# A change to a kernel

A Trainium2 kernel in raw Bass. Each change is traced through the code before it is run; then its result is given, and at the end why.

## The inputs

From the reference program:

~~~python
D_MODEL = 1024
BATCH = 1
SEQ = 512
DEPTH = 1
HEAD_DIM = 64
GROUP_WIDTH = D_MODEL // 4
MIX_WIDTH = 4 * GROUP_WIDTH
N_GROUP_HEADS = GROUP_WIDTH // HEAD_DIM
SHORT_CONV_K = 3
DSWA_CONFIGS = ((128, 1), (512, 4), (2048, 16))
POOL_WINDOWS = (2, 4, 8, 16)
POOL_GROUP = GROUP_WIDTH // len(POOL_WINDOWS)
ROPE_THETA = 500000.0
ROPE_DIM = HEAD_DIM // 4
Q_BLOCK = 128
MEM_LEN = 256
XA_HEADS = 4
XA_HEAD_DIM = D_MODEL // XA_HEADS
D_FF = ((8 * D_MODEL // 3 + 127) // 128) * 128
FFN_CONV_K = 3
RMS_EPS = 1e-6
NEG_INF = -1e30
FORGET_BIAS_INIT = 3.0
N_IN = 3 * GROUP_WIDTH + 3 * GROUP_WIDTH + 3 * GROUP_WIDTH + N_GROUP_HEADS + GROUP_WIDTH
DEPTH_2 = 2
N_A = DEPTH_2 // 2
N_B = DEPTH_2 - N_A
CHUNK = 128
D_GATE = D_MODEL
N_GROUPS = 8
GROUP_DIM = D_GATE // N_GROUPS
N_HEADS = 8
V_DIM = 2 * HEAD_DIM
QK_WIDTH = N_HEADS * 2 * HEAD_DIM
V_WIDTH = N_HEADS * V_DIM
D_FF_2 = int(math.ceil(8 * D_MODEL / 3 / 256) * 256)
EPS = 1e-6
_drawn_inputs = setup_inputs
def setup_inputs(seed=0):
    out = dict(first_inputs(seed))
    for name, value in second_inputs(seed + 1).items():
        if name != "x":
            out[name + "_2"] = value
    return out
def setup_inputs(seed=0):
    import zlib
    import numpy as np
    out = dict(_drawn_inputs(seed))
    spreads = {}
    factors = {'b_forget': 64.0,
     'pool_scale': 5.366,
     'g_xa': 8.0,
     'g_mem': 8.0,
     'g_ffn': 3.279,
     'b_norm_2': 3.349,
     'b_lambda_2': 5.808,
     'b_subln_2': 3.457}
    for name, (base, spread) in spreads.items():
        noise = np.random.default_rng([zlib.crc32(name.encode()), seed]).standard_normal(out[name].shape)
        drawn = base * np.exp(spread * noise) if base else spread * noise
        out[name] = __import__('jax').numpy.asarray(drawn.astype(out[name].dtype))
    for name, factor in factors.items():
        out[name] = (out[name] * factor).astype(out[name].dtype)
    return out
~~~

## The kernel

This version passes the check below. Parts that the changes do not touch are left out, as marked.

~~~python
import math
from contextlib import ExitStack
import numpy as np
import concourse.bass as bass
from concourse import mybir
F32 = mybir.dt.float32
F32R = mybir.dt.float32r
I32 = mybir.dt.int32
ALU = mybir.AluOpType
ACT = mybir.ActivationFunctionType
AX = mybir.AxisListType
P = 128
D = 1024
S = 512
KC = D // P
M = 256
MB = M // P
TB = S // P
HD = 64
FF = 2816
FC = FF // P
# ... lines 22 to 32 left out
ROPE_DIM = HD // 4
# ... lines 34 to 56 left out
def stored(u):
# ... lines 58 to 71 left out
CAT = {}
# ... lines 73 to 83 left out
def bass_two_blocks(nc, weights, x_cols, mem_cols, positions, params, consts, dil_table, head_rows, alibi_table, head_picks,
# ... lines 85 to 88 left out
    def stage(name, *signals):
        return {s: sem(f"{name}_{s}") for s in signals}
# ... lines 91 to 99 left out
    with ctx:
# ... lines 101 to 109 left out
        r_rows = sb("r_rows", [P, TB])
        rms_rows = sb("rms_rows", [P, TB])
# ... lines 112 to 118 left out
        r_cols = sb("r_cols", [P, S])
        squares = sb("squares", [P, 2, S])
        square_sum = sb("square_sum", [P, S])
# ... lines 122 to 137 left out
        memory = dict(
            sq=sb("mem_sq", [P, 2, M], F32, m_ctx), acc=sb("mem_acc", [P, M], F32, m_ctx),
            diagonal=sb("mem_diagonal", [P, M], F32, m_ctx), rms_rows=sb("mem_rms_rows", [P, MB], F32, m_ctx),
            r_cols=sb("mem_r_cols", [P, M], F32, m_ctx), r_rows=sb("mem_r_rows", [P, MB], F32, m_ctx))
# ... lines 142 to 185 left out
        xa.update(q=sb("xa_q", [P, KC, S], F32, c_ctx))
# ... lines 187 to 213 left out
        da["late"] = sb("da_late", [P, KC, S], F32R, late_ctx)
# ... lines 215 to 241 left out
        result = sb("result", [P, KC, S], F32, o_ctx)
        o_ctx.close()
        ps = ctx.enter_context(nc.psum_tensor("ps", [P, 8, S], F32))
        ident = con[:, CAT["ident"]:CAT["ident"] + P]
        ones = con[:, CAT["ones"]:CAT["ones"] + P]
        causal = con[:, CAT["causal"]:CAT["causal"] + P]
        def column(name, c=0, rows=slice(0, P)):
            return par[rows, bass.ds(AT[name] + c, 1)]
# ... lines 250 to 257 left out
        x_ready = sem("x_ready")
        xg_hi_ready = sem("xg_hi_ready")
        xg_ready = sem("xg_ready")
        sq_ready = sem("squares_ready")
        summed = sem("squares_summed")
        sums_ready = sem("square_sums_ready")
        rms_ready = sem("rms_ready")
# ... lines 265 to 268 left out
        w_in = stage("w_in", "evacuated", "v_ready")
        gate = stage("gate", "steps", "abs_exp", "c", "turned", "rows")
        rot = stage("rope", "steps", "trig", "swapped", "prod", "prod_cos", "done")
        small = stage("mixer", "steps", "conv", "pooled", "product", "hi")
        mix_ready = sem("mix_ready")
        a1 = stage("at1", "staged_hi", "staged", "v_staged", "scores", "least", "exps", "inv", "probs", "turned", "pt_hi", "pt",
                   "pv", "out_hi", "bias", "bias_steps")
        a2 = stage("at2", "staged_hi", "staged", "v_staged", "scores", "least", "exps", "inv", "probs", "turned", "pt_hi", "pt",
                   "pv", "out_hi", "out")
        a3 = stage("at3", "staged_hi", "staged", "v_staged", "scores", "least", "exps", "inv", "second", "weighed", "probs",
                   "turned", "pt_hi", "pt", "pv", "out", "bias", "sq", "summed", "rms", "spread", "normed", "out_hi",
                   "out_lo")
        lams = stage("lambda", "dots", "exps_done")
        mem = stage("mem", "hi", "lo", "sq", "summed", "sums", "rms", "r", "k_ready", "values", "v_ready")
        xqs = stage("xq", "ready")
        ffn_stages = {"up": stage("up", "scaled", "tapped", "steps", "gated", "product", "hid_hi", "hid", "zero"),
                      "gu": stage("gu", "scaled", "gated", "product", "hid_hi", "hid")}
        GATED = {"gu0": 0, "gu1": FC}
        a_in = stage("a_in", "scaled", "u", "v", "steps", "v_sq", "std", "normed", "v_hi", "v_lo",
                     "w", "w_hi", "w_lo", "first", "z_done", "z", "product", "hi", "ready")
        kv = stage("kv", "v", "qk", "xb_hi", "xb", "zero")
        proj_sums = sem("residual_sums")
        early = stage("early", "first", "added")
        EARLY = tuple(name for name, _ in UNITS if name.endswith("_early"))
# ... lines 293 to 302 stand in the diff
        IDLE_PRODUCTS = 13
        ROWS = {"mix": 0, "first": 1, "a": 2, "kv": 3}
        MIX_EARLY_BANKS = (3, 2, 4, 5, 4, 5, 4, 5)
        block = ctx.enter_context(nc.Block())
        @block.sync
        def _(sp):
            sp.dma_start(par[:], params).then_inc(loads["input"], 16)
            sp.dma_start(x[:, 0:2, :], x_cols[:, 0:2, :]).then_inc(loads["input"], 16)
            sp.dma_start(w_raw[:, 0, :], weights[0]).then_inc(w_loaded[0], 16)
            sp.dma_start(x[:, 2:KC // 2, :], x_cols[:, 2:KC // 2, :]).then_inc(loads["second"], 16)
            sp.dma_start(x[:, KC // 2:, :], x_cols[:, KC // 2:, :]).then_inc(loads["rest"], 16)
            sp.dma_start(w_raw[:, 1, :], weights[1]).then_inc(w_loaded[1], 16)
            def rows(u):
                sp.wait_ge(w_ready, u - 1)
                sp.dma_start(w_raw[:, u % 2, :], weights[stored(u)]).then_inc(w_loaded[u % 2], 16)
            def rows_of(u0, u1):
# ... lines 319 to 321 left out
                if u1 - u0 >= 4:
                    with sp.Fori(u0 // 2, u1 // 2) as i:
                        for s in range(2):
                            sp.wait_ge(w_ready, i * 2 + (s - 1))
                            sp.dma_start(w_raw[:, s, :], weights[bass.ds(i * 2 + s + stored(u0) - u0, 1), :, :].rearrange("u p n -> p (u n)")
# ... lines 327 to 330 left out
            def last_columns(u1):
                for f in range(LAST):
                    u = u1 - LAST + f
                    sp.wait_ge(w_ready, u - 1)
                    sp.dma_start(w_raw[:, u % 2, :].rearrange("p (k n) -> p k n", k=LAST),
                                 weights[stored(u1 - LAST):stored(u1 - LAST) + LAST, :, 2 * P * f:2 * P * (f + 1)].rearrange("k p n -> p k n")
                                 ).then_inc(w_loaded[u % 2], 16)
            def row_pairs(u0):
                for f in range(LAST):
                    u, k, half = u0 + f, 2 * (f // 2), slice(S * (f % 2), S * (f % 2 + 1))
                    sp.wait_ge(w_ready, u - 1)
                    sp.dma_start(w_raw[:, u % 2, :].rearrange("p (k n) -> p k n", k=2),
                                 weights[stored(u0) + k:stored(u0) + k + 2, :, half].rearrange("k p n -> p k n")
                                 ).then_inc(w_loaded[u % 2], 16)
            done = 2
            for name, n in UNITS:
                if name in RESIDUALS or name in EARLY:
                    rows_of(done, FIRST[name] + n - LAST)
                    if name == "xo_early":
                        row_pairs(FIRST[name])
                    else:
# ... lines 352 to 359 stand in the diff
        def _(pe):
            def product(to, wh, wl, xh, xl, start, stop):
                nc.tensor.matmul(to, wh, xh, start=start, stop=False)
                nc.tensor.matmul(to, wh, xl, start=False, stop=False)
                return nc.tensor.matmul(to, wl, xh, start=False, stop=stop)
            def tile(s, k):
                return w_hi[:, s, k * P:(k + 1) * P], w_lo[:, s, k * P:(k + 1) * P]
            def panel(u, i, to, hi, lo, chunks_ready=None, half_way=None):
# ... lines 368 to 371 left out
                for k in range(KC):
                    if k == KC // 2:
                        if u == 0:
                            pe.wait_ge(w_ready, 1)
                        if half_way is not None:
                            half_way()
                    if chunks_ready is not None:
# ... lines 379 to 382 left out
            def square_sums(norm, bank, rows_bank=None, sums=square_sum):
                pe.wait_ge(summed, KC * (NORM[norm] + 1))
                nc.tensor.matmul(ps[:, bank, :], ones, sums[:], start=True, stop=True).then_inc(sums_ready, 1)
                if rows_bank is not None:
                    for b in range(TB):
                        mm = nc.tensor.matmul(ps[:, rows_bank, b:b + 1], sums[:, b * P:(b + 1) * P],
                                              ones[:, 0:1], start=True, stop=True)
# ... lines 390 to 447 left out
            def hidden(name, norm, st, base):
# ... lines 449 to 454 left out
                pe.wait_ge(st["scaled"], before + 2)
                panel(u0 + 3, None, ps[:, base + 1, :], xg_hi, xg_lo)
                with pe.Fori(1, FC - 1) as i:
                    for s in range(2):
                        pe.wait_ge(st["scaled"], at(before + s + 1, i, 2))
# ... lines 460 to 563 left out
            def memory_half(t):
                m, half = t // 2, t % 2
# ... lines 566 to 570 left out
                        mm = nc.tensor.matmul(ps[:, 5, block_], ones, memory["diagonal"][:, block_], start=True, stop=True)
# ... lines 572 to 727 left out
            def spatial_group(g):
# ... lines 729 to 732 left out
                for b in range(TB):
                    if g == 0:
                        pe.wait_ge(a_in["v_lo"], b + 1)
                    bank, cols = 4 + 2 * (g % 2) + b // 2, b % 2 * 2 * P
# ... lines 737 to 741 left out
            for p in range(2, KC):
                pe.wait_ge(a_in["scaled"], p - 1)
# ... lines 744 to 763 left out
            pe.wait_ge(r_ready, NORM["kv"] + 1)
            pe.wait_ge(rows_ready, ROWS["kv"] + 1)
            pe.wait_ge(x_ready, KC * NORM["kv"])
# ... lines 767 to 792 left out
            def heads_turned(g, bank):
# ... lines 794 to 797 left out
                mm.then_inc(a3["spread"], 1)
            def head_spread(h, bank):
# ... lines 800 to 805 left out
                nc.tensor.matmul(ps[:, bank, :], pick, lo, start=False, stop=True).then_inc(a3["spread"], 1)
# ... lines 807 to 814 left out
            def diff_item(n):
# ... lines 816 to 840 left out
                def weigh(n):
                    s, pair = n // TB, n % TB // 2
# ... lines 843 to 878 left out
                if n in COLUMN_ITEMS:
                    output_column(COLUMN_ITEMS.index(n))
# ... lines 881 to 889 left out
            for h, bank in ((4, 1), (5, 2), (6, 0), (7, 1)):
                if h == 7:
                    pe.wait_ge(a3["normed"], 5)
                head_spread(h, bank)
            output_column(7)
            into_residual("bo", KC, 4, da["xb_hi"], da["xb_lo"], a3["out_lo"], lambda k: k + 1,
                          {0: (a3["pt"], 4 * N_DIFF), 2: (a3["out"], N_DIFF + 1), 3: (early["added"], ADDED["bo_early"] + KC - 1),
                           4: (a3["normed"], N_DIFF), 7: (early["added"], ADDED["bo_early"] + KC)}, LAST)
            st = ffn_stages["gu"]
            hidden("gu1", "ffn1", st, 4)
# ... lines 900 to 912 stand in the diff
                                      start=True, stop=True)
            mm.then_inc(finals["spread"], 1)
        @block.scalar
        def _(act):
            def split(u, i=None):
                if u >= N_UNITS:
                    return
                act.wait_ge(w_loaded[u % 2], at(16 * (u // 2 + 1), i, 16))
                if u >= 2:
                    act.wait_ge(used, at(u - 1, i, 2))
                nc.scalar.activation(w_hi[:, u % 2, :], w_raw[:, u % 2, :], ACT.Copy).then_inc(w_hi_ready, 1)
            def norm_input(norm, gain, finals_only=False, first_split=None):
                n = NORM[norm]
                for c in range(KC):
                    act.wait_ge(x_ready, KC * (n - 1) + c + 1)
                    if not finals_only:
                        nc.scalar.activation(xg_hi[:, c, :], x[:, c, :], ACT.Copy, scale=column(gain, c)).then_inc(xg_hi_ready, 1)
                    k = KC * n + c
                    if first_split is not None and c % 2:
# ... lines 932 to 939 stand in the diff
                    act.wait_ge(a_in["first"], 4)
                    nc.scalar.activation(first["sums"][:], first["sums"][:], ACT.Sqrt, bias=column("eps"), scale=1.0 / D).then_inc(rms_ready, 1)
                    nc.scalar.activation(first["sums_rows"][:], first["sums_rows"][:], ACT.Sqrt, bias=column("eps"),
                                         scale=1.0 / D).then_inc(rows_rms_ready, 1)
                    return
# ... lines 945 to 950 stand in the diff
                if rows_bank is not None:
                    act.wait_ge(rows_sums_ready, ROWS[norm] + 1)
                nc.scalar.activation(square_sum[:], ps[:, bank, :], ACT.Sqrt, bias=column("eps"), scale=1.0 / D).then_inc(rms_ready, 1)
                if rows_bank is not None:
                    if ROWS[norm]:
                        act.wait_ge(rows_ready, ROWS[norm])
                    nc.scalar.activation(rms_rows[:], ps[:, rows_bank, 0:TB], ACT.Sqrt, bias=column("eps"),
                                         scale=1.0 / D).then_inc(rows_rms_ready, 1)
            def into_residual(name, n, norm, gain, done=0):
# ... lines 960 to 970 left out
                norm_input(norm, gain, gain is None, u0 + n - LAST + 2)
            act.wait_ge(small["steps"], 1)
            nc.scalar.activation(rope["win"][:, 0:16], rope["pad"][:, 0:16], ACT.Copy)
            act.wait_ge(loads["input"], 2 * 16)
            u0 = FIRST["w_in"]
            for c in range(KC):
# ... lines 977 to 980 left out
                nc.scalar.activation(xg_hi[:, c, :], x[:, c, :], ACT.Copy, scale=column("g_mix", c)).then_inc(xg_hi_ready, 1)
                if c == 0:
                    act.wait_ge(w_loaded[0], 16)
                    nc.scalar.activation(w_hi[:, 0, 0:S], w_raw[:, 0, 0:S], ACT.Copy).then_inc(first_half, 1)
                if c == 1:
                    nc.scalar.activation(w_hi[:, 0, S:], w_raw[:, 0, S:], ACT.Copy).then_inc(w_hi_ready, 1)
# ... lines 987 to 989 left out
            for c in range(KC):
# ... lines 991 to 994 left out
                nc.scalar.activation(squares[:, c % 2, :], x[:, c, :], ACT.Square).then_inc(sq_ready, 1)
# ... lines 996 to 1007 left out
            nc.scalar.activation(rope["g1"][0:N_FORGET, :], mix["proj"][0:N_FORGET, 0, :], ACT.Abs,
                                 bias=column("b_forget", 0, slice(0, N_FORGET))).then_inc(gate["abs_exp"], 1)
            act.wait_ge(gate["abs_exp"], 1)
            nc.scalar.activation(rope["g2"][0:N_FORGET, :], rope["g1"][0:N_FORGET, :], ACT.Exp, scale=-1.0).then_inc(gate["abs_exp"], 1)
# ... lines 1012 to 1019 left out
            for c in range(GC):
                act.wait_ge(small["conv"], c + 1)
                nc.scalar.activation(mix["hi"][:, c, :], mix["proj"][:, 1 + c, :], ACT.Copy).then_inc(small["hi"], 1)
            for c in range(GC):
                act.wait_ge(small["product"], c + 1)
                nc.scalar.activation(mix["hi"][:, GC + c, :], ps[:, c, :], ACT.Copy, scale=column("pool_scale", c)).then_inc(small["hi"], 1)
# ... lines 1026 to 1028 left out
            nc.scalar.activation(mix["nci"][:].rearrange("p b h -> p (b h)"), ps[:, 2, 0:TB * N_FORGET], ACT.Copy,
                                 scale=-1.0).then_inc(gate["rows"], 1)
            def gate_rows(h):
# ... lines 1032 to 1034 left out
                nc.scalar.activation(mix["proj"][:, 1 + h, :], ps[:, 6 + h % 2, :], ACT.Copy).then_inc(gate["rows"], 1)
# ... lines 1036 to 1040 left out
            act.dma_start(square_sum[:], mem_cols[:, 4:6, :].rearrange("p c t -> p (c t)")).then_inc(loads["later"], 16)
# ... lines 1042 to 1046 left out
            def stage_part(g, name, src, scale):
                to = at1[f"{name}{g % 2}"].rearrange("p (a n) -> p a n", a=src.shape[1])
                return nc.scalar.activation(to, src, ACT.Copy, scale=scale).then_inc(a1["staged_hi"], 1)
# ... lines 1050 to 1066 left out
            def hi(t):
# ... lines 1068 to 1071 left out
                nc.scalar.activation(turned_probs(t)[0][:, 0:w], ps[:, 2 + t % 2, 0:w], ACT.Copy).then_inc(a1["pt_hi"], 1)
            def output(g):
                act.wait_ge(a1["pv"], 8 * (g + 1))
                for h in range(2):
                    rows = slice(HD * h, HD * h + HD)
                    nc.scalar.activation(mix["hi"][rows, 4 + g, :], ps[0:HD, 4 + h, :], ACT.Copy).then_inc(a1["out_hi"], 1)
            def memory_in(c):
                if c == 0:
                    act.wait_ge(loads["later"], N_MEM * 16)
                nc.scalar.activation(mem_split(xg_hi, c), mem_input(c), ACT.Copy, scale=column("g_mem", c)).then_inc(mem["hi"], 1)
                if c >= 2:
                    act.wait_ge(mem["summed"], c - 1)
                nc.scalar.activation(memory["sq"][:, c % 2, :], mem_input(c), ACT.Square).then_inc(mem["sq"], 1)
            def memory_out(t):
                if t == 1:
                    act.wait_ge(mem["sums"], 1)
                    nc.scalar.activation(memory["rms_rows"][:], ps[:, 5, M:M + MB], ACT.Sqrt, bias=column("eps"),
                                         scale=1.0 / D).then_inc(mem["rms"], 1)
                if t == 2:
                    act.wait_ge(mem["sums"], 2)
                    nc.scalar.activation(memory["r_cols"][:], ps[:, 5, 0:M], ACT.Copy).then_inc(mem["rms"], 1)
                m = t // 2 - 1
                if t % 2 == 0 and 0 <= m < 2 * KC:
                    if m in (KC + 3, KC + 7):
                        h = (m - KC) // 4
                        act.wait_ge(mem["r"], 1)
                        for b in range(MB):
# ... lines 1099 to 1102 left out
                            nc.scalar.activation(xa["v"][:, b, h * S:(h + 1) * S], ps[:, 6 + b, :], ACT.Copy,
                                                 scale=memory["r_rows"][:, b:b + 1]).then_inc(mem["v_ready"], 1)
# ... lines 1105 to 1194 left out
            def conv_turn(i, first):
# ... lines 1196 to 1198 left out
                for s, (src, to) in enumerate(((ffn["ua"], ffn["ta"]), (ffn["ug"], ffn["tg"]))):
# ... lines 1200 to 1204 left out
                    nc.scalar.activation(to[:], src[:, 2:S + 2], ACT.Copy,
                                         scale=column("w_ffconv", at(2 * 2 * FC + s * FC, i, 1))).then_inc(st["tapped"], 1)
# ... lines 1207 to 1231 left out
            for h in range(2):
# ... lines 1233 to 1240 left out
                for b in range(TB):
                    bank = ((2, 3, 4, 5), (6, 7, 0, 1))[h][b]
                    nc.scalar.activation(sg["v"][:, b, h * S:(h + 1) * S], ps[:, bank, :], ACT.Gelu_apprx_tanh,
                                         scale=r_rows[:, b:b + 1], accum_out=sg["v_sum"][:, b, h:h + 1]).then_inc(a_in["v"], 1)
            u0 = FIRST["a_u"]
            def gelu(p):
                act.wait_ge(a_in["scaled"], p + 1)
                nc.scalar.activation(sg["u"][:, p, :], sg["u"][:, p, :], ACT.Gelu_apprx_tanh).then_inc(a_in["u"], 1)
            def v_hi(b):
                act.wait_ge(a_in["normed"], b + 1)
                nc.scalar.activation(sg["v_hi"][:, b, :], sg["v"][:, b, :], ACT.Copy).then_inc(a_in["v_hi"], 1)
            def product_hi(g):
                act.wait_ge(a_in["product"], g + 1)
                nc.scalar.activation(sg["hi"][:, g, :], sg["u"][:, g, :], ACT.Copy).then_inc(a_in["hi"], 1)
            for b in range(TB):
                act.wait_ge(a_in["steps"], 2)
                nc.scalar.activation(sg["hi"][:, 2 * b:2 * b + 2, :], sg["v"][:, b, :].rearrange("p (a n) -> p a n", a=2),
                                     ACT.Square, bias=sg["mean"][:, b:b + 1], accum_out=sg["v_sq"][:, b:b + 1]).then_inc(a_in["v_sq"], 1)
# ... lines 1259 to 1261 left out
            nc.scalar.activation(sg["std"][:], sg["v_sq"][:], ACT.Sqrt, bias=column("eps"), scale=1.0 / D).then_inc(a_in["std"], 1)
# ... lines 1263 to 1276 left out
            def swiglu(name, norm, base):
# ... lines 1278 to 1280 left out
                def turn(i, first):
                    act.wait_ge(st["scaled"], at(2 * done + 1, i, 2))
# ... lines 1283 to 1287 left out
                    nc.scalar.activation(ffn["hi"][:, bass.ds(at(0, i, 1), 1), :].rearrange("p a n -> p (a n)"), ffn["h"][:],
                                         ACT.Copy).then_inc(st["hid_hi"], 1)
# ... lines 1290 to 1299 left out
            for h in range(2):
                for u in range(u0 + 4 * h + 2 * (h == 0), u0 + 4 * h + 4):
                    split(u + 2)
                    if h:
                        for c in range(2 * (u - u0 - 4), 2 * (u - u0 - 4) + 2):
                            nc.scalar.activation(da["xb_hi"][:, c, :], x[:, c, :], ACT.Copy,
                                                 scale=column("b_norm", c)).then_inc(kv["xb_hi"], 1)
                act.wait_ge(used, u0 + 4 * h + 4)
                act.wait_ge(rows_ready, ROWS["kv"] + 1)
                for b in range(TB):
                    bank = ((2, 3, 4, 5), (6, 7, 0, 1))[h][b]
                    nc.scalar.activation(da["v"][:, b, h * S:(h + 1) * S], ps[:, bank, :], ACT.Copy,
                                         scale=r_rows[:, b:b + 1]).then_inc(kv["v"], 1)
# ... lines 1313 to 1315 left out
            def diff_item(n):
                def hi(n):
# ... lines 1318 to 1322 left out
                    nc.scalar.activation(turned_pair(s, b // 2)[0][:, 0:b + 1, b % 2, :],
                                         ps[:, 4 + n % 2, 0:w].rearrange("p (j n) -> p j n", n=P), ACT.Copy).then_inc(a3["pt_hi"], 1)
# ... lines 1325 to 1331 left out
                def second(n):
# ... lines 1333 to 1335 left out
                    nc.scalar.activation(at3["e"][:, k, 0:w], at3["e"][:, k, 0:w], ACT.Copy,
                                         scale=at3["second"][:, k:k + 1]).then_inc(a3["weighed"], 1)
                def output(h):
                    act.wait_ge(a3["pv"], 2 * (h + 1))
                    nc.scalar.activation(da["o"][:, h, :], ps[:, 6, :], ACT.Copy).then_inc(a3["out"], 1)
# ... lines 1341 to 1350 left out
                if n == 8:
                    act.wait_ge(r_ready, NORM["kv"] + 1)
                    act.dma_start(square_sum[0:4, :], head_picks[0:4, 0:4 * P]).then_inc(loads["later"], 16)
                if n >= 11 and n % TB == 3:
                    head_square(n // TB - 2)
                if n == 24:
                    act.wait_ge(kv["qk"], 2 * N_DIFF - 1)
                    act.wait_ge(loads["later"], (N_MEM + N_SPATIAL_TABLES + 2) * 16)
                    nc.scalar.activation(head_picks_r, square_sum[0:4, :], ACT.Copy).then_inc(a3["rms"], 1)
# ... lines 1360 to 1373 left out
            def head_square(h):
# ... lines 1375 to 1378 left out
                nc.scalar.activation(head_squares(h), da["o"][:, h, :].rearrange("p (b t) -> p b t", b=TB),
                                     ACT.Square).then_inc(a3["sq"], 1)
            def heads_rms(g):
                act.wait_ge(a3["summed"], 4 * (g + 1))
                nc.scalar.activation(head_r[:, 16 * g:16 * g + 16], ps[:, 2, 16 * g:16 * g + 16], ACT.Sqrt, bias=column("eps"),
                                     scale=1.0 / P).then_inc(a3["rms"], 1)
            def heads_hi(g):
                act.wait_ge(a3["spread"], 5 * g + 1)
                nc.scalar.activation(token_rows(g)[0], ps[0:4, 3 if g == 0 else 0, :], ACT.Copy).then_inc(a3["rms"], 1)
            def head_hi(h):
                act.wait_ge(a3["normed"], h + 1)
                nc.scalar.activation(da["xb_hi"][:, h, :], da["o"][:, h, :], ACT.Copy).then_inc(a3["out_hi"], 1)
# ... lines 1391 to 1395 left out
            heads_hi(1)
            for h in range(4, N_DIFF):
                head_hi(h)
            split(FIRST["bo"] + 1)
            into_residual("bo", LAST, "ffn1", "ffn_norm1")
# ... lines 1401 to 1406 stand in the diff
                if u >= N_UNITS:
                    return
                dve.wait_ge(w_hi_ready, at(u + 1, i, 2))
                nc.vector.tensor_tensor(w_lo[:, u % 2, :], w_raw[:, u % 2, :], w_hi[:, u % 2, :].bitcast(F32),
                                        ALU.subtract).then_inc(w_ready, 1)
            def gained(norm, gain, c):
                dve.wait_ge(xg_hi_ready, KC * SPLIT[norm] + c + 1)
                nc.vector.scalar_tensor_tensor(out=xg_lo[:, c, :], in0=x[:, c, :], scalar=column(gain, c),
                                               in1=xg_hi[:, c, :].bitcast(F32), op0=ALU.mult,
                                               op1=ALU.subtract).then_inc(xg_ready, 1)
            def norm_r(norm, rows=False):
                n = NORM[norm]
                dve.wait_ge(rms_ready, n + 1)
                nc.vector.reciprocal(r_cols[:], square_sum[:]).then_inc(r_ready, 1)
                if rows:
                    dve.wait_ge(rows_rms_ready, ROWS[norm] + 1)
                    nc.vector.reciprocal(r_rows[:], rms_rows[:]).then_inc(rows_ready, 1)
                dve.wait_ge(r_ready, n + 1)
            def scaled(to, bank, signal, cols=S, r=None):
                return nc.vector.tensor_tensor(to, ps[:, bank, 0:cols], r_cols[:] if r is None else r,
# ... lines 1427 to 1429 left out
            def into_residual(name, n, norm, gain, bank0, done=0):
# ... lines 1431 to 1440 left out
                    split(u0 + n - LAST)
                    split(u0 + n - LAST + 1)
                for j in range(KC):
                    if j % 2:
# ... lines 1445 to 1452 stand in the diff
                        split(u0 + n - LAST + 2 + j // 2)
                if gain is not None:
                    gained(norm, gain, KC - 1)
                split(u0 + n + 1)
            def early_sum(name, j, bank):
# ... lines 1458 to 1461 left out
                nc.vector.tensor_tensor(x[:, j, :], ps[:, bank, :], x[:, j, :], ALU.add).then_inc(early["added"], 1)
            nc.vector.memset(squares[:, 0, 0:2 * P], 0.0).then_inc(idle, 1)
            for c in range(KC):
# ... lines 1465 to 1477 left out
                gained("mix", "g_mix", c)
# ... lines 1479 to 1481 left out
            for h in range(2):
                a, b = (lam_in[:, (2 * h + k) * HD:(2 * h + k + 1) * HD] for k in range(2))
                nc.vector.tensor_tensor_reduce(a, a, b, 1.0, 0.0, ALU.mult, ALU.add, lam_dot[:, h:h + 1]).then_inc(lams["dots"], 1)
            nc.vector.tensor_tensor(par[:, AT["a_gain"]:AT["a_gain"] + KC], par[:, AT["g_first"]:AT["g_first"] + KC],
                                    par[:, AT["a_norm"]:AT["a_norm"] + KC], ALU.mult).then_inc(lams["dots"], 1)
            nc.vector.tensor_scalar(subln[:], column("b_subln"), 1.0 - LAMBDA_INIT, None, ALU.mult).then_inc(lams["dots"], 1)
# ... lines 1488 to 1518 left out
            nc.vector.tensor_scalar(lam[:], lam_exp[:, 0:1], lam_exp[:, 1:2], LAMBDA_INIT, ALU.subtract,
                                    ALU.add).then_inc(lams["exps_done"], 1)
            counted[0] = 0
            g1, g2, g3, g4 = (t[0:N_FORGET, :] for t in (rope["g1"], rope["g2"], rope["g3"], rope["g4"]))
            def gate_steps(p):
# ... lines 1524 to 1544 left out
                if p == 7:
                    nc.vector.tensor_tensor_scan(mix["c_rows"][0:N_FORGET, :], g3, g2, 0.0, ALU.mult, ALU.add).then_inc(gate["c"], 1)
# ... lines 1547 to 1553 left out
            for c in range(4):
# ... lines 1555 to 1564 left out
                nc.vector.tensor_tensor(pc, pc, rope["prod"][:], ALU.add).then_inc(rot["done"], 1)
# ... lines 1566 to 1642 left out
                        nc.vector.tensor_scalar(memory["diagonal"][:, b * P:(b + 1) * P], ident, memory["r_rows"][:, b:b + 1], None,
                                                ALU.mult).then_inc(mem["r"], 1)
# ... lines 1645 to 1824 left out
                nc.vector.tensor_tensor(to_rows[:], to_rows[:] if k else ps[:, 1, 0:TB], first["r_rows"][:],
                                        ALU.mult).then_inc(a_in["first"], 1)
# ... lines 1827 to 1905 left out
            for c in range(KC):
                nc.vector.scalar_tensor_tensor(out=x[:, c, :], in0=x[:, c, :], scalar=column("g_first", c), in1=first["r"][:],
                                               op0=ALU.mult, op1=ALU.mult).then_inc(x_ready, 1)
            dve.wait_ge(x_ready, KC * NORM["a"])
            into_residual("a_out", KC, "ffn0", "ffn_norm0", 0, 1)
            def swiglu(name, norm, base):
# ... lines 1912 to 1915 left out
                def turn(i, first):
# ... lines 1917 to 1922 left out
                    dve.wait_ge(st["scaled"], at(2 * done + 2, i, 2))
# ... lines 1924 to 1959 left out
            def diff_item(n):
                def least(n):
# ... lines 1962 to 1969 left out
                    for h in range(2):
                        k = 2 * (n % DIFF_SLOTS) + h
                        dve.wait_ge(a3["scores"], 2 * n + h + 1)
                        nc.vector.tensor_tensor_reduce(at3["e"][:, k, 0:w], ps[:, h, 0:w],
                                                       da["bias"][:, s % 2, S - P - b * P:S - P - b * P + w], 1.0, FAR,
                                                       ALU.add, ALU.min, at3["least"][:, k:k + 1]).then_inc(a3["least"], 1)
                def inverse(n):
                    k = 2 * (n % DIFF_SLOTS)
                    dve.wait_ge(a3["exps"], 2 * n + 2)
                    nc.vector.reciprocal(at3["inv"][:, k:k + 2], at3["sums"][:, k:k + 2]).then_inc(a3["inv"], 1)
# ... lines 1980 to 2029 left out
            def heads_inverse(g):
                dve.wait_ge(a3["rms"], 4 * g + 2)
                i = 16 * g
                nc.vector.reciprocal(head_r[:, 32 + i:48 + i], head_r[:, i:i + 16]).then_inc(a3["rms"], 1)
# ... lines 2034 to 2037 left out
            def head_normed(h, bank):
                dve.wait_ge(a3["spread"], 5 * (h // 4) + h % 4 + 2)
                nc.vector.scalar_tensor_tensor(out=da["o"][:, h, :], in0=da["o"][:, h, :], scalar=subln[:, 0:1],
                                               in1=ps[:, bank, :], op0=ALU.mult, op1=ALU.mult).then_inc(a3["normed"], 1)
# ... lines 2042 to 2060 left out
            head_lo(6)
            output_column(7)
            head_lo(7)
            split(FIRST["bo"] + 1)
            dve.wait_ge(early["added"], ADDED["bo_early"] + KC)
# ... lines 2066 to 2079 stand in the diff
        def _(pool):
            def sum_squares(norm, sums=square_sum):
                n = NORM[norm]
                for c in range(KC):
                    k = KC * n + c
                    pool.wait_ge(sq_ready, k + 1)
                    if c == 0:
                        nc.gpsimd.tensor_copy(sums[:], squares[:, 0, :]).then_inc(summed, 1)
                    else:
                        pool.wait_ge(summed, k)
                        nc.gpsimd.tensor_tensor(sums[:], sums[:], squares[:, c % 2, :], ALU.add).then_inc(summed, 1)
# ... lines 2091 to 2136 left out
            for c in range(KC):
# ... lines 2138 to 2140 left out
                else:
                    pool.wait_ge(mem["summed"], c)
                    nc.gpsimd.tensor_tensor(memory["acc"][:], memory["acc"][:], memory["sq"][:, c % 2, :], ALU.add).then_inc(mem["summed"], 1)
            pool.wait_ge(gate["rows"], 1 + N_FORGET)
            with pool.Fori(0, GC) as c:
                for m in range(8):
# ... lines 2147 to 2150 left out
                    nc.gpsimd.tensor_tensor(to, mix["proj"][:, bass.ds(1 + h + c * 2, 1), 0:w].rearrange("p a n -> p (a n)"),
                                            mix["nci"][:, b, bass.ds(h + c * 2, 1)].to_broadcast([P, w]), ALU.add).then_inc(a1["bias_steps"], 1)
                    pool.wait_ge(a1["bias_steps"], at(m + 1, c, 8))
                    to = mix["proj"][:, 5 + m % 2, w - P:w]
                    nc.gpsimd.tensor_tensor(to, to, causal, ALU.add).then_inc(a1["bias"], 1)
# ... lines 2156 to 2163 left out
            def parts_of(set_, n_split, c, *parts):
                for k, (name, src) in enumerate(parts):
                    n = src.shape[1]
                    hi, lo = (at3[f"{name}{half}{set_}"][:].rearrange("p (a n) -> p a n", a=n) for half in ("hi", "lo"))
                    nc.gpsimd.tensor_tensor(hi, src, da["zero"][:].unsqueeze(2).to_broadcast(src.shape),
                                            ALU.add).then_inc(a3["staged_hi"], 1)
# ... lines 2170 to 2174 left out
            def stage_qk(s, c):
                first_pair = c is None
                if not first_pair:
                    pool.wait_ge(a3["scores"], at(8 * (s - 1), c, 16))
                for k, name in enumerate(("k", "q")):
                    if k:
                        if not first_pair:
                            pool.wait_ge(a3["least"], at(8 * (s - 1), c, 16))
                        nc.gpsimd.tensor_tensor(da["bias"][:, s, :], da["alibi"][:], column("slopes", at(s, c, 2)).to_broadcast([P, BAND]),
# ... lines 2184 to 2187 left out
            def stage_v(s, c, base, n_split):
                if c is not None or base + s >= 2:
# ... lines 2190 to 2193 left out
            stage_qk(1, None)
            stage_v(0, None, 0, 4)
            with pool.Fori(1, N_DIFF // 2) as c:
                for s in range(2):
                    stage_qk(s, c)
# ... lines 2199 to 2208 stand in the diff
    return w.reshape(k // P, P, n // P, P).transpose(2, 1, 0, 3).reshape(n // P, P, -1)
def _rows(w, per_unit):
    k, n = w.shape
    return w.reshape(k // P // per_unit, per_unit, P, n).transpose(0, 2, 1, 3).reshape(-1, P, per_unit * n)
def _halves(w):
# ... lines 2214 to 2221 left out
def _constants():
    con = np.zeros((P, N_CONSTS), np.float32)
    eye = np.eye(P, dtype=np.float32)
    con[:, CAT["ident"]:CAT["ident"] + P] = eye
    con[:, CAT["ones"]:CAT["ones"] + P] = 1.0
    perm = np.zeros((P, P), np.float32)
    half = ROPE_DIM // 2
    for h in range(P // HD):
        for f in range(half):
            perm[h * HD + f + half, h * HD + f] = -1.0
            perm[h * HD + f, h * HD + f + half] = 1.0
# ... lines 2233 to 2254 left out
def _lay_out(i):
# ... lines 2256 to 2287 left out
    half = ROPE_DIM // 2
# ... lines 2289 to 2321 left out
~~~

## The check

Each version is built for the chip and then run in the instruction-level simulator with its race detector on. The run must end, and the outputs must be finite and agree with the reference within bounds. A version can fail by a data race, a semaphore race, a deadlock, NaN or inf, wrong values, a read of memory that it has not written, or a refusal by the build. The simulator fills memory that was never written with NaN and refuses most reads of bytes that still belong to an earlier tile. The race detector takes semaphore waits and drains, with what follows from them, as order. Queue order serves between TensorE's matmuls and transposes, except in the row-tile case below; on another engine it does not order a compute instruction's write after an earlier compute instruction's read, whatever the distance. It also counts as data races, when nothing orders them, two engines on one PSUM bank and 32-partition quadrant, reads included; two matmuls from different row tiles of one tiling mode into one bank and quadrant; and two Pool instructions in which different Q7 cores both read or both write the same 16 partitions, the cores being counted from each operand's start partition. A wait on an engine's compute instruction covers its earlier compute instructions. Most reads of SBUF or PSUM bytes last written under another tensor's name are refused, padding included.

## Change 1, to the kernel above

~~~diff
--- before.py
+++ after.py
@@ -293,10 +293,12 @@
         ADDED = {"w_out_early": 0, "xo_early": KC, "bo_early": 3 * KC}
         FIRSTS = {"w_out_early": 0, "xo_early": KC // 2, "bo_early": 2 * KC}
         RESIDUALS = ("w_out", "xo", "down", "a_out", "down0", "bo", "down1")
-        finals = stage("final", "pairs", "r_rows", "diagonal", "spread", "scaled", "stored")
+        finals = stage("final", "pairs", "r_rows", "diagonal", "spread", "scaled", "stored", "copied", "late")
         NORM = {"mix": 0, "xa": 1, "ffn": 2, "first": 3, "a": 4, "ffn0": 5, "kv": 6, "ffn1": 7, "final": 8}
         SPLIT = {"mix": 0, "xa": 1, "ffn": 2, "first": 3, "ffn0": 4, "kv": 5, "ffn1": 6}
-        final = dict(squares=result, diagonal=square_sum[:])
+        POOL_RESULTS = (0, 1)
+        HALF = (slice(0, S // 2), slice(S // 2, S))
+        final = dict(squares=result, diagonal=square_sum[:], gained=squares, copy=r_cols[:])
         FINAL_BANKS = [(6 + b) % 8 for b in range(TB)]
         OPENING_BANKS = (0, 1, 4, 5, 6)
         OPENING = len(OPENING_BANKS)
@@ -352,8 +354,8 @@
                         last_columns(FIRST[name] + n)
                     done = FIRST[name] + n
             rows_of(done, N_UNITS)
-            for c in range(KC):
-                sp.wait_ge(finals["scaled"], c + 1)
+            for c in range(len(POOL_RESULTS), KC):
+                sp.wait_ge(finals["scaled"], c + 1 - len(POOL_RESULTS))
                 sp.dma_start(out[:, c, :], result[:, c, :]).then_inc(finals["stored"], 16)
             sp.wait_ge(finals["stored"], 16 * KC)
         @block.tensor
@@ -900,13 +902,20 @@
             into_residual("down1", FC, 6, ffn["hi"], ffn["lo"], st["hid"], lambda k: FC + k + 1,
                           {0: (r_ready, NORM["ffn1"] + 1), 6: (st["scaled"], 4 * FC - 1), 7: (st["scaled"], 4 * FC)})
             pe.wait_ge(x_ready, KC * (NORM["final"] - 1) + TB)
-            for c in range(0, KC, 2):
-                pe.wait_ge(finals["pairs"], c // 2 + 1)
-                for b in range(TB):
-                    mm = nc.tensor.matmul(ps[:, FINAL_BANKS[b], 0:1], final["squares"][:, c, b * P:(b + 1) * P], ones[:, 0:1],
-                                          start=c == 0, stop=c == KC - 2)
-            mm.then_inc(sums_ready, 1)
-            pe.wait_ge(x_ready, KC * NORM["final"])
+            pe.wait_ge(finals["pairs"], KC - 2)
+            for b in range(TB):
+                nc.tensor.matmul(ps[:, FINAL_BANKS[b], 0:1], final["squares"][:, 0, b * P:(b + 1) * P], ones[:, 0:1],
+                                 start=True, stop=False)
+            for b in range(TB):
+                if b % 2 == 0:
+                    pe.wait_ge(sq_ready, KC * (NORM["final"] + 1) + b // 2)
+                mm = nc.tensor.matmul(ps[:, FINAL_BANKS[b], 0:1], final["squares"][:, KC - 1, b * P:(b + 1) * P], ones[:, 0:1],
+                                      start=False, stop=True)
+                if b % 2:
+                    mm.then_inc(sums_ready, 1)
+            pe.wait_ge(x_ready, KC * NORM["final"] + 1)
+            for _ in range(4):
+                nc.tensor.matmul(ps[:, 3, 0:P], ident, ident, start=True, stop=True)
             for b in range(TB):
                 pe.wait_ge(finals["diagonal"], b + 1)
                 mm = nc.tensor.matmul(ps[:, 2, b * P:(b + 1) * P], ones, final["diagonal"][:, b * P:(b + 1) * P],
@@ -932,8 +941,18 @@
                         split(first_split + c // 2)
                     if k >= 2 and not finals_only:
                         act.wait_ge(summed, k - 1)
+                    if finals_only and c == KC - 1:
+                        for half in range(2):
+                            if half:
+                                act.wait_ge(x_ready, KC * n + 1)
+                            nc.scalar.activation(final["squares"][:, c, HALF[half]], x[:, c, HALF[half]],
+                                                 ACT.Square).then_inc(sq_ready, 1)
+                        continue
                     to = final["squares"][:, c, :] if finals_only else squares[:, c % 2, :]
                     nc.scalar.activation(to, x[:, c, :], ACT.Square).then_inc(sq_ready, 1)
+                    if finals_only and c in POOL_RESULTS:
+                        nc.scalar.activation(final["gained"][:, POOL_RESULTS.index(c), :], x[:, c, :], ACT.Copy,
+                                             scale=column("g_final", c)).then_inc(finals["copied"], 1)
             def norm_rms(norm, bank=None, rows_bank=None):
                 n = NORM[norm]
                 if norm == "a":
@@ -945,6 +964,8 @@
                 act.wait_ge(sums_ready, n + 1)
                 if norm == "final":
                     for b in range(0, TB, 2):
+                        if b:
+                            act.wait_ge(sums_ready, n + 2)
                         sums = ps[:, FINAL_BANKS[b]:FINAL_BANKS[b] + 2, 0:1].rearrange("p b n -> p (b n)")
                         nc.scalar.activation(rms_rows[:, b:b + 2], sums, ACT.Sqrt, bias=column("eps"), scale=1.0 / D).then_inc(rms_ready, 1)
                     return
@@ -1401,6 +1422,11 @@
             swiglu("gu1", "ffn1", 4)
             into_residual("down1", FC, "final", None)
             norm_rms("final")
+            act.wait_ge(finals["spread"], 1)
+            nc.scalar.activation(final["copy"], ps[:, 2, :], ACT.Copy).then_inc(finals["copied"], 1)
+            for k, c in enumerate(POOL_RESULTS):
+                act.wait_ge(finals["late"], k + 1)
+                act.dma_start(out[:, c, :], result[:, c, :]).then_inc(finals["stored"], 16)
         @block.vector
         def _(dve):
             def split(u, i=None):
@@ -1445,8 +1471,9 @@
                         dve.wait_ge(used, u0 + n - LAST + j // 2 + 1)
                     else:
                         dve.wait_ge(proj_sums, KC // 2 * RESIDUALS.index(name) + j // 2 + 1)
-                    nc.vector.tensor_tensor(x[:, j, :], ps[:, (bank0 + j) % 8, :], x[:, j, :],
-                                            ALU.add).then_inc(x_ready, 1)
+                    for part in HALF if gain is None and j == KC - 1 else (slice(0, S),):
+                        nc.vector.tensor_tensor(x[:, j, part], ps[:, (bank0 + j) % 8, part], x[:, j, part],
+                                                ALU.add).then_inc(x_ready, 1)
                     if j and gain is not None:
                         gained(norm, gain, j - 1)
                     if j % 2 and j < KC - 1:
@@ -2066,14 +2093,15 @@
             into_residual("bo", LAST, "ffn1", "ffn_norm1", 4)
             swiglu("gu1", "ffn1", 4)
             into_residual("down1", FC, "final", None, 6)
-            dve.wait_ge(rms_ready, NORM["final"] + TB // 2)
-            nc.vector.reciprocal(r_rows[:], rms_rows[:]).then_inc(finals["r_rows"], 1)
-            dve.wait_ge(finals["r_rows"], 1)
-            for b in range(TB):
-                nc.vector.tensor_scalar(final["diagonal"][:, b * P:(b + 1) * P], ident, r_rows[:, b:b + 1], None,
-                                        ALU.mult).then_inc(finals["diagonal"], 1)
+            for pair in range(TB // 2):
+                dve.wait_ge(rms_ready, NORM["final"] + pair + 1)
+                nc.vector.reciprocal(r_rows[:, 2 * pair:2 * pair + 2], rms_rows[:, 2 * pair:2 * pair + 2]).then_inc(finals["r_rows"], 1)
+                dve.wait_ge(finals["r_rows"], pair + 1)
+                for b in (2 * pair, 2 * pair + 1):
+                    nc.vector.tensor_scalar(final["diagonal"][:, b * P:(b + 1) * P], ident, r_rows[:, b:b + 1], None,
+                                            ALU.mult).then_inc(finals["diagonal"], 1)
             dve.wait_ge(finals["spread"], 1)
-            for c in range(KC):
+            for c in range(len(POOL_RESULTS), KC):
                 nc.vector.scalar_tensor_tensor(out=result[:, c, :], in0=x[:, c, :], scalar=column("g_final", c), in1=ps[:, 2, :],
                                                op0=ALU.mult, op1=ALU.mult).then_inc(finals["scaled"], 1)
         @block.gpsimd
@@ -2199,10 +2227,15 @@
                     stage_v(s - 1, c, 0, 3 * s + 1)
             stage_v(1, None, N_DIFF - 2, 3 * N_DIFF - 1)
             sum_squares("ffn1")
-            for c in range(0, KC, 2):
-                pool.wait_ge(sq_ready, KC * NORM["final"] + c + 2)
-                pair = final["squares"][:, c, :]
-                nc.gpsimd.tensor_tensor(pair, pair, final["squares"][:, c + 1, :], ALU.add).then_inc(finals["pairs"], 1)
+            for c in range(1, KC - 1):
+                pool.wait_ge(sq_ready, KC * NORM["final"] + c + 1)
+                if c > 1:
+                    pool.wait_ge(finals["pairs"], c - 1)
+                total = final["squares"][:, 0, :]
+                nc.gpsimd.tensor_tensor(total, total, final["squares"][:, c, :], ALU.add).then_inc(finals["pairs"], 1)
+            pool.wait_ge(finals["copied"], len(POOL_RESULTS) + 1)
+            for k, c in enumerate(POOL_RESULTS):
+                nc.gpsimd.tensor_tensor(result[:, c, :], final["gained"][:, k, :], final["copy"], ALU.mult).then_inc(finals["late"], 1)
     return nc
 def _tiles(w):
     k, n = w.shape
~~~

### Trace

1. The hunks, in order.
- Names: `finals` gains "copied" and "late"; `POOL_RESULTS = (0, 1)`; `HALF` is columns 0:256 and 256:512; `final["gained"]` is `squares`, `final["copy"]` is `r_cols`.
- SP: stores chunks 2..7 only, after `scaled` 1..6; still waits for `stored` 128.
- PE: ones-matmuls read chunks 0 and 7 of `result` into column 0 of `FINAL_BANKS` = 6, 7, 0, 1; `sums_ready` rises twice; four filler matmuls into bank 3.
- ACT `norm_input`: chunk 7 is squared in halves; chunks 0 and 1 are scaled by `g_final` into `squares`, raising `copied`.
- ACT `norm_rms`: second pair waits for `sums_ready` n+2.
- ACT tail: copies `ps[:, 2, :]` into `r_cols`; stores chunks 0 and 1 after `late`.
- DVE `into_residual`: j = 7 of "down1" is added in halves.
- DVE tail: reciprocal and diagonal per pair; results for chunks 2..7.
- Pool: chunks 1..6 are summed into chunk 0; then `result[:, 0:2]` = gained × copy.

2. `x_ready`. With n = 8, the final residual starts from `KC * (n - 1)` = 56. Chunks j = 0..6 give 57..63, the first half of j = 7 gives 64, the second 65. ACT waits for 56 + c + 1: 57 at c = 0, 64 at c = 7, which is the first half, and `KC * n + 1` = 65 for the second half. PE waits for 65 before banks 2 and 3. Bank (6 + j) % 8 makes j = 4 read bank 2 and j = 5 read bank 3, both done by 62. The filler matmuls therefore meet no reader of bank 3. The counts fit.

3. `sq_ready`. The old Pool wait `KC * 8 + c + 2` fixes the base at 64. Chunks 0..6 give 65..71, the halves 72 and 73. Pool waits for 64 + c + 1: 66 at c = 1, which covers chunk 0 too, 69 at c = 4, 71 at c = 6. PE waits for 72 at b = 0 (columns 0:256, first half) and 73 at b = 2. Each read follows its writer.

4. Pool's running sum. At c = 2 the wait is `pairs` 1, at c = 6 it is 5; the sixth add brings 6, which is PE's `KC - 2`. All operands start at partition 0, so each core keeps its own partitions. The total is chunks 0..6 plus chunk 7, all eight.

5. PSUM accumulation. Each b has its own bank, with `start=True` on chunk 0 and `start=False, stop=True` on chunk 7, so no group clears another's bits. DVE's reads of banks 6, 7, 0, 1 (j = 0..3) end at `x_ready` 60, the kept wait `KC * 7 + TB`. ACT reads banks 6 and 7 at `sums_ready` 9, raised by b = 1, while PE goes on to write banks 0 and 1; those are read at 10, raised by b = 3. No bank is shared in time.

6. DVE per pair. `rms_ready` 9 covers `rms_rows[:, 0:2]`, 10 covers 2:4; the old wait `8 + TB // 2` = 10 confirms the base. `r_rows` 1 and 2 guard the same-engine scalar reads. `diagonal` counts 1..4, as PE expects.

7. Writes into `squares`. Is the last reader done? Pool's `sum_squares("ffn1")` read both slots, and the last two ACT Squares of "ffn1" wrote them. PE's `square_sums` waits on `summed`, `norm_r` follows through `rms_ready`, and the printed "down1" wait `(r_ready, NORM["ffn1"] + 1)` puts the down1 matmuls after that. DVE's `x_ready` 57 follows those matmuls, and ACT waits for 57 before c = 0. The chain holds, and the bytes keep the name `squares`.

8. Write into `r_cols`. Its last readers are DVE's `scaled` calls of "gu1". ACT waits for `spread` 1, which follows PE's wait on `diagonal`, raised by later DVE instructions; a wait on those covers DVE's earlier ones. Pool reads it at `copied` 3: two gained copies and this copy. Ordered on both sides.

9. Pool's writes to `result[:, 0:2]`. Chunk 0 was read by PE before `spread`, and chunk 1 by Pool's own add at `pairs` 1. `copied` 3 follows `spread`, which follows PE's wait on `pairs` 6. ACT's stores wait for `late` 1 and 2. DVE's writes to chunks 2..7 follow `spread` in the same way. Pool touches SBUF operands only, all fp32, which is legal.

10. `stored`. Six DMAs from SP and two from ACT give 8 × 16 = 128, and the only wait is for the full 128, which needs every increment. No partial count is trusted, and nothing waits in a cycle: `late` needs `copied`, which needs `spread`.

11. Bank 2 after `spread`. ACT runs `act.wait_ge(finals["spread"], 1)` and then `nc.scalar.activation(final["copy"], ps[:, 2, :], ACT.Copy)`. DVE runs `dve.wait_ge(finals["spread"], 1)` and then six `scalar_tensor_tensor` with `in1=ps[:, 2, :]`. Both read all 128 partitions of bank 2, so all four quadrants. Does any wait separate them? DVE waits on nothing between `spread` and the loop; it never waits on `copied`. ACT's earlier waits are `sums_ready` 10 and `x_ready` 65, none after DVE's results, and it never waits on `scaled`. Both blocks are printed in full in the diff. The Trainium skill, "PSUM — Partial Sum Buffer", states that two engines on one bank and quadrant at once collide, a ScalarE read against a VectorE read included. The check counts the same pair as a data race. The two reads are released by one increment and are unordered.

12. Space. Two semaphores are added and no tensor; the semaphore total cannot be formed from the printed lines.

13. Weighing. The counts, the accumulation groups and the reused SBUF buffers close in steps 2 to 10. The one fault is step 11: ScalarE and VectorE read PSUM bank 2 with no order between them, on every schedule, near the end of the run. The forecast is a data race reported as a PSUM bank conflict on bank 2.

Verdict before the run: it fails with a data race (chance of passing: 4 in 100).

### Result

The version failed with a data race.

~~~text
PsumBankConflict: PSUM bank conflict (core 0): Activation READ(ps) and the earlier DVE READ(ps) both use PSUM bank 2, partitions 0-31, and nothing orders them: the earlier instruction is DVE instruction #1577 and engine Activation is only synchronized with DVE instructions through #1571.
Prior Instruction I-10155 : DVE TensorScalarPtr out=[dt.float32@result_set+3584:[[4096, 128], [1, 512]]] in=[dt.float32@x_set+3584:[[4096, 128], [1, 512]], dt.float32@par_set+95:[[258, 128], [1, 1]], dt.float32@ps_set+1024:[[4096, 128], [1, 512]]] op0=AluOpType.mult reverse0=False op1=AluOpType.mult reverse1=False apply_transpose=False is_tensor_scalar_addr=False is_scalar_tensor_tensor=True is_tensor_tensor_scan=False negate_second_output=False  update:S[final_scaled]++1
Current Instruction I-7863 : ACT Activation wait:S[final_spread]>=1 out=[dt.float32@r_cols_set:[[512, 128], [1, 512]]] in=[dt.float32@ps_set+1024:[[4096, 128], [1, 512]], 0, 1, 0] func=ActivationFunctionType.Copy  update:S[final_copied]++1
~~~

## Trying a fix

Step 11 found this: the message's ACT Copy is I-7863, and I-10155, DVE #1577, is the sixth result, chunk 7 (3584 / 512), beyond the synchronized #1571. DVE must wait for `copied` 3 before its loop; Pool and DVE then still share the results.

~~~diff
--- before.py
+++ after.py
@@ -2102,4 +2102,5 @@
                                             ALU.mult).then_inc(finals["diagonal"], 1)
             dve.wait_ge(finals["spread"], 1)
+            dve.wait_ge(finals["copied"], len(POOL_RESULTS) + 1)
             for c in range(len(POOL_RESULTS), KC):
                 nc.vector.scalar_tensor_tensor(out=result[:, c, :], in0=x[:, c, :], scalar=column("g_final", c), in1=ps[:, 2, :],
~~~

ACT raises `copied` to 1 and 2 with the gained chunks and to 3 with the bank 2 copy, so every DVE read of bank 2 follows that copy. The copy needs only `spread`, which DVE's earlier diagonals feed, so no cycle arises. No semaphore, tensor or increment is added. The remaining risk is a second fault hidden behind this one; steps 2 to 10 held when recounted, so a pass is likely. Chance of passing: 92 in 100.

The patched version passed the check.

The run confirms that the added wait cures the fault and that the counts and space pass; the patched version was not run on a chip. It gives up only the overlap of ScalarE's copy with VectorE's results; Pool still computes chunks 0 and 1 beside them. "DVE must wait" is too strong: ScalarE could wait for `scaled` 6. "Every DVE read of bank 2" is too wide: the add at j = 4 reads it earlier.

## Why change 1 failed

The rule comes from the message and agrees with the Trainium skill, "PSUM — Partial Sum Buffer": two engines may not use one bank and quadrant at once, reads included. In the passing kernel VectorE was the bank's only reader after `spread`, so its wait on TensorE was enough. A chip would be harmed too: by that page, overlapping reads raise `PSUM_COLLISION` and mostly return wrong data (not run on a chip here).

The trace in hindsight. Step 11 decided it. Step 7 rested on left-out lines, the bodies of PE's `hidden` and `into_residual`; the wait before DVE's first add, on `proj_sums`, is printed. Step 8's last readers of `r_cols` lie in the left-out part of `swiglu`. The patched version leaves those lines alone and passes, which settles both doubts and the open semaphore total of step 12 for the simulator.

To carry over. When a change gives a PSUM bank a second reading engine, check that ScalarE and VectorE are ordered against each other or read different banks or quadrants; a shared wait on the producer's semaphore orders each after the matmul, not one after the other.
